# A change to a kernel

A Trainium2 kernel in Tile. Each change is traced through the code before it is run; then its result is given, and at the end why.

## The inputs

From the reference program:

~~~python
D_MODEL = 1024
BATCH = 1
SEQ = 512
DEPTH = 1
GRID_W = 64
CTX_LEN = 256
RMS_EPS = 1e-6
D_MIX = 2 * D_MODEL
HEAD_DIM = 64
SSD_WIDTH = D_MIX // 2
SSD_HEADS = SSD_WIDTH // HEAD_DIM
SSD_GROUPS = 4
SSD_HPG = SSD_HEADS // SSD_GROUPS
SSD_STATE = 128
SSD_CONV = 5
SSD_CHUNK = 128
SSD_CONV_DIM = SSD_WIDTH + 2 * SSD_GROUPS * SSD_STATE
HY_WIDTH = D_MIX - SSD_WIDTH
HY_HEADS = HY_WIDTH // HEAD_DIM
HY_ORDER = 2
HY_SHORT = 3
HY_EMB = 33
HY_BANDS = (HY_EMB - 1) // 2
HY_HIDDEN = 64
HY_TARGET = 1e-2
HY_FAST_DECAY = 0.3
HY_SLOW_DECAY = 1.5
HY_MAX_DECAY = math.log(HY_TARGET) / HY_FAST_DECAY
HY_MIN_DECAY = math.log(HY_TARGET) / HY_SLOW_DECAY
PEER_HEADS = 8
PEER_KEYS = 128
PEER_EXPERTS = PEER_KEYS * PEER_KEYS
PEER_TOPK = 16
PEER_DKEY = 256
PEER_BLOCK = 128
OFF_XBC = SSD_WIDTH
OFF_DT = OFF_XBC + SSD_CONV_DIM
OFF_HY = OFF_DT + 2 * SSD_HEADS
D_IN_PROJ = OFF_HY + (HY_ORDER + 1) * HY_WIDTH
DEPTH_2 = 2
N_EVEN = (DEPTH_2 + 1) // 2
N_ODD = DEPTH_2 // 2
def setup_inputs(seed=0):
    out = dict(first_inputs(seed))
    for name, value in second_inputs(seed + 1).items():
        if name != "x":
            out[name + "_2"] = value
    return out
def setup_inputs(seed=0):
    import zlib
    import numpy as np
    out = dict(_drawn_inputs(seed))
    spreads = {}
    factors = {'ssd_d': 2.803}
    for name, (base, spread) in spreads.items():
        noise = np.random.default_rng([zlib.crc32(name.encode()), seed]).standard_normal(out[name].shape)
        drawn = base * np.exp(spread * noise) if base else spread * noise
        out[name] = jnp.asarray(drawn.astype(out[name].dtype))
    for name, factor in factors.items():
        out[name] = (out[name] * factor).astype(out[name].dtype)
    return out
~~~

## The kernel

This version passes the check below. Parts that the changes do not touch are left out, as marked.

~~~python
# ... lines 1 to 4 stand in the diff
import concourse.tile as tile
from concourse import mybir
F32 = mybir.dt.float32
F32R = mybir.dt.float32r
BF = mybir.dt.bfloat16
I32 = mybir.dt.int32
U32 = mybir.dt.uint32
AF = mybir.ActivationFunctionType
OP = mybir.AluOpType
PSUM = bass.MemoryType.PSUM
DRAM = bass.MemoryType.DRAM
T = 512
TC = 256
D = 1024
STAGGER = 8
HALF = (slice(0, 256), slice(256, 512))
STEPS = 4 * (7 + 32)
NU = 56
def cm(v):
    v = np.asarray(v)
    n = -(-v.size // 128)
    o = np.zeros((n * 128,), v.dtype)
    o[:v.size] = v.ravel()
    return np.ascontiguousarray(o.reshape(n, 128).T)
def wlay(w, g=128, nch=1):
    k, n = w.shape
    kc = k // 128 // nch
    return np.ascontiguousarray(w.reshape(nch, kc, 128, n // g, g).transpose(3, 0, 2, 1, 4)).reshape(n // g * nch, 128, kc * g)
def pad_k(w, k):
    o = np.zeros((k, w.shape[1]), w.dtype)
    o[:w.shape[0]] = w
    return o
class Vecs:
    def __init__(self):
        self.cols, self.at, self.n = [], {}, 0
    def add(self, name, a):
        self.at[name] = (self.n, a.shape[1])
        self.n += a.shape[1]
        self.cols.append(a)
def f32r_round(a):
    b = np.ascontiguousarray(a.astype(np.float32)).view(np.uint32).astype(np.uint64)
    lsb = (b >> 12) & 1
    b = (b + 0x7FF + lsb) & 0xFFFFF000
    return b.astype(np.uint32).view(np.float32)
# ... lines 49 to 64 left out
def prep(inp):
# ... lines 66 to 107 left out
    a['pv'] = i['peer_v'][0].reshape(128, 128, 1024)
# ... lines 109 to 140 left out
    for at, x in parts:
        o[at:at + x.size, 0] = x
    return o
def prep2(a, i, v):
# ... lines 145 to 159 left out
    a['evout'] = wlay(i['ev_w_out_2'][0])
# ... lines 161 to 186 left out
    a['odout'] = wlay(i['od_w_out_2'][0])
# ... lines 188 to 195 left out
    same = (p[:, None] // 64) == (p[None, :] // 64)
# ... lines 197 to 200 left out
class Kern:
    def __init__(self, ctx, tc, ap, at, dbg=None):
        self.tc, self.nc, self.ap, self.at, self.dbg = tc, tc.nc, ap, at, dbg or {}
# ... lines 204 to 221 left out
    def v(self, name, j=None, n=1):
        s, w = self.at[name]
        if j is None:
# ... lines 225 to 244 left out
    def weights(self, src, first, n, f, last=None, l_eng=None):
        fs = f if isinstance(f, list) else [f]
        for i in range(first, first + n, 2):
            m = min(2, first + n - i)
            w = [fs[(i + q) % len(fs)] for q in range(m)]
            raw = self.wp.tile([128, 2, max(fs)], F32, name='wraw', bufs=2)
# ... lines 251 to 254 left out
                    self.nc.sync.dma_start(raw[:, q, 0:w[q]], src[i + q, :, 0:w[q]])
            for q in range(m):
                if last is not None and i + q == first + n - 1:
                    yield self.split(last, raw[:, q, 0:w[q]], 'wx')
                else:
                    yield self.wsplit(raw[:, q, 0:w[q]], l_eng)
    def wsplit(self, raw, l_eng=None):
        self.wn += 1
        if self.we is not None and self.wn % 3 == 0:
            return self.split(self.we, raw, 'we', l_eng=l_eng)
        return self.split(self.wp, raw, 'wd', bufs=2, l_eng=l_eng)
    def dense(self, src, first, n, kt, movs, evac, chunks=None, g=128, head=0, tail=0, last=None, l_eng=None, early=(0, 0)):
        for _ in self.dense_steps(src, first, n, kt, movs, evac, chunks, g, head, tail, last, l_eng, early):
            pass
    def dense_steps(self, src, first, n, kt, movs, evac, chunks=None, g=128, head=0, tail=0, last=None, l_eng=None, early=(0, 0)):
        chunks = chunks or [kt]
        ws = self.weights(src, first * len(chunks), n * len(chunks), [c * g for c in chunks], last, l_eng)
        def by_halves(n, done):
            w = [[next(ws) for _ in chunks] for _ in range(n)]
            (m, xh, xl), = movs
            pss = [self.mmps() for _ in range(n)] if done is None else None
            for half in HALF:
                for i in range(n):
                    ps = pss[i] if pss else self.mmps()
                    k = 0
                    for kc, (h, l) in zip(chunks, w[i]):
                        for q in range(kc):
                            s = slice(q * g, q * g + g)
                            self.mm3(ps[0:g, half], h[:, s], l[:, s], xh(k)[:, half], xl(k)[:, half], k == 0, k == kt - 1)
                            k += 1
                    if done:
                        done(i, ps[:, half], half)
            return pss
        if head:
            for i, ps in enumerate(by_halves(head, None)):
                evac(first + i, [ps])
                yield
        if early[0]:
            (m, xh, xl), = movs
            w = [next(ws) for _ in range(early[0])]
            pss = [self.mmps() for _ in w]
            for ks in (range(early[1]), range(early[1], kt)):
                for i, ((h, l), ps) in enumerate(zip(w, pss)):
# ... lines 298 to 305 stand in the diff
            k = 0
            for kc in chunks:
                h, l = next(ws)
                for (m, xh, xl), ps in zip(mv, pss):
                    for q in range(kc):
                        s = slice(q * g, q * g + g)
                        self.mm3(ps[0:g, 0:m], h[:, s], l[:, s], xh(k + q), xl(k + q), k + q == 0, k + q == kt - 1)
                k += kc
            evac(t, pss)
            yield
        if tail:
            by_halves(tail, lambda i, ps, half: evac(first + n - tail + i, [ps], half))
            yield
    def softplus(self, pool, x, out, tmpname, p, n):
        nc = self.nc
        t = [pool.tile([128, n], F32, name=f'{tmpname}{j}') for j in range(4)]
        ax, e, r, q = (u[:p] for u in t)
        nc.scalar.activation(ax, x, AF.Abs)
        nc.scalar.activation(e, ax, AF.Exp, scale=-1.0)
        nc.vector.tensor_scalar(r, e, 2.0, None, op0=OP.add)
        nc.vector.reciprocal(r, r)
        nc.vector.tensor_mul(e, e, r)
        nc.vector.tensor_mul(r, e, e)
        nc.vector.tensor_scalar(q, r, 2.0 / 15, 2.0 / 13, op0=OP.mult, op1=OP.add)
        for j in (11, 9, 7, 5, 3, 1):
            nc.vector.tensor_mul(q, q, r)
            nc.vector.tensor_scalar(q, q, 2.0 / j, None, op0=OP.add)
        nc.vector.tensor_mul(q, q, e)
        nc.vector.scalar_tensor_tensor(out, x, 0.0, q, op0=OP.max, op1=OP.add)
    def rstd_small(self, pool, ps, n, scale, eps, name):
        nc = self.nc
        v = pool.tile([128, n], F32, name=name + 'v')
        r = pool.tile([128, n], F32, name=name + 'r')
        t = pool.tile([128, n], F32, name=name + 't')
        nc.vector.tensor_scalar(v, ps, scale, eps, op0=OP.mult, op1=OP.add)
        nc.vector.tensor_scalar(r.bitcast(I32), v.bitcast(I32), -0.5, 1597463007.0, op0=OP.mult, op1=OP.add)
        for _ in range(3):
            nc.vector.tensor_mul(t, r, r)
            nc.vector.scalar_tensor_tensor(t, t, -0.5, v, op0=OP.mult, op1=OP.mult)
            nc.vector.scalar_tensor_tensor(r, t, 1.5, r, op0=OP.add, op1=OP.mult)
        return r
    def col_bcast(self, out, col, n):
        for c in range(n):
# ... lines 349 to 362 left out
            raw = self.wp.tile([128, 2, 1024], F32, name='wraw', bufs=2)
# ... lines 364 to 376 left out
    def ssd_rows(self, pool, fl, fc):
        nc = self.nc
        with self.tc.tile_pool(name='sr', bufs=1) as tp:
            raw = self.wp.tile([128, 2, 256], F32, name='wraw', bufs=2)
# ... lines 381 to 404 left out
            for dst, mf, mb in ((cum, self.le, self.ge), (rem, self.gt, self.lt)):
# ... lines 406 to 408 left out
                pv = ps[:, 0:192].rearrange('p (d c h) -> p c d h', d=2, c=6)
                dv = dst.rearrange('p c (d h) -> p c d h', d=2)
                if dst is cum:
                    nc.scalar.copy(dv, pv)
                else:
                    nc.scalar.activation(dv, pv, AF.Exp)
# ... lines 415 to 435 left out
    def conv(self, tp, ps, n, taps, bias, name, bufs=3):
# ... lines 437 to 448 left out
    def ssd_group(self, g, tp, R, more, got, mod):
# ... lines 450 to 459 left out
        def scaled(tab, c, d, name, bufs, eng=nc.gpsimd):
            o = tp.tile([128, 4, 64], F32, name=name, bufs=bufs)
            w = R[tab][:, c, 16 * d + 4 * g:16 * d + 4 * g + 4]
            eng.tensor_mul(o, xT(c), w[:, :, None].to_broadcast([128, 4, 64]))
# ... lines 464 to 466 left out
        for i in range(6):
            for d in range(2):
# ... lines 469 to 477 left out
                pv = ps[:, 0:256].rearrange('p (h d) -> p h d', h=4)
                if prev[d] is None:
                    nc.scalar.copy(new, pv)
                else:
                    dc = R['dec'][:, c, 16 * d + 4 * g:16 * d + 4 * g + 4]
                    nc.gpsimd.tensor_mul(new, prev[d], dc[:, :, None].to_broadcast([128, 4, 64]))
                    nc.vector.tensor_add(new, new, pv)
# ... lines 485 to 494 left out
        pv = ps.rearrange('p (c l) -> p c l', c=4)
        CBu = tp.tile([128, 4, 128], F32, name='CBu')
        CBl = tp.tile([128, 4, 128], F32, name='CBl')
        nc.vector.tensor_mul(CBu, pv, self.le[:, None, :].to_broadcast([128, 4, 128]))
        nc.vector.tensor_mul(CBl, pv, self.ge[:, None, :].to_broadcast([128, 4, 128]))
# ... lines 500 to 557 left out
    def ssd(self, tp, fl, fc, mod):
# ... lines 559 to 562 left out
        def evac(t, pss):
# ... lines 564 to 579 left out
        proj = self.dense_steps(self.ap['win'], 0, 24, 8, lambda t: [ml, mc] if t % 6 < 3 else [ml], evac)
        R = self.ssd_rows(tp, fl, fc)
        for _ in range(4):
# ... lines 583 to 586 left out
    def phase_a(self):
# ... lines 588 to 591 left out
        with tc.tile_pool(name='fl', bufs=1) as flp:
            with tc.tile_pool(name='fc', bufs=1) as fcp:
                self.mod(self.cst)
                with tc.tile_pool(name='xin', bufs=1) as xp, tc.tile_pool(name='hf', bufs=1) as hf:
# ... lines 596 to 600 left out
                    x = xp.tile([128, 8, T], F32, name='x')
                    c = xp.tile([128, 8, TC], F32, name='ctx')
                    sl, sc = Stat(self, xp, x, 1e-6, False), Stat(self, xp, c, 1e-6, False, ('csq', 'cqa', '', ''), n=TC)
                    for i in range(5):
# ... lines 605 to 609 left out
                        for _ in range(2 if i in (2, 3) else 1):
# ... lines 611 to 621 left out
                    for _ in filters:
                        pass
                with tc.tile_pool(name='ss', bufs=1) as ss:
                    self.ssd(ss, fl, fc, mod)
            with tc.tile_pool(name='hy', bufs=1) as hy:
# ... lines 627 to 641 left out
    def dft(self, tp, dst, src, cs):
        for _ in self.dft_steps(tp, dst, src, cs):
            pass
# ... lines 645 to 661 left out
    def long_conv(self, tp, u, K, out):
# ... lines 663 to 665 left out
        for half in range(2):
# ... lines 667 to 672 left out
            pv = ps.rearrange('p (i c) -> p i c', i=2)
            nc.scalar.copy(uh[:, o], pv)
            nc.vector.tensor_sub(ul[:, o], pv, uh[:, o].bitcast(F32))
            yield
        U = tp.tile([128, 2, 2, 512], F32, name='hyU', bufs=2)
# ... lines 678 to 681 left out
        K = K()
        uc, us, kc, ks = U[:, :, 0], U[:, :, 1], K[:, :, 0], K[:, :, 1]
        t2 = [tp.tile([128, 2, 512], F32, name=f'hyp{i}') for i in range(2)]
        nc.vector.tensor_mul(Y[:, :, 0], uc, kc)
        nc.gpsimd.tensor_mul(t2[0], us, ks)
        nc.vector.tensor_mul(Y[:, :, 1], uc, ks)
# ... lines 688 to 692 left out
        V = tp.tile([128, 2, 2, 512], F32, name='hyU', bufs=2)
# ... lines 694 to 741 left out
    def hy_filters(self, tp):
# ... lines 743 to 747 left out
        def transform(n, fh, fo):
            for cs in range(2):
                K = tp.tile([128, 2, 512], F32, name='hyK', bufs=2)
                yield from self.dft_steps(tp, K, lambda lt, cs: (fh[lt][:, cs], fo[lt][:, cs]), cs)
# ... lines 752 to 754 left out
        for n in range(8):
# ... lines 756 to 786 left out
            for _ in last:
                pass
            last = transform(n, fh, fo)
            yield
        for _ in last:
            pass
    def hy_chain(self, tp, s, u, K):
        nc = self.nc
        y = []
        yield from self.long_conv(tp, [u[s, 0, j] for j in range(2)], lambda: K[s, 0], y)
        pv = lambda a: a.rearrange('p (j e) -> p e j', e=2)
        po = lambda a: a.rearrange('p (e j) -> p e j', e=2)
        z = []
        for j in range(2):
            t1 = tp.tile([128, T], F32, name='hyt1', bufs=2)
            nc.vector.scalar_tensor_tensor(pv(t1), pv(u[s, 0, j]), self.v('hfb0', 2 * s + j), po(y[j]), op0=OP.mult, op1=OP.add)
# ... lines 803 to 807 left out
        for _ in range(3):
            yield
        y = []
        yield from self.long_conv(tp, z, lambda: K[s, 1], y)
        pst = self.mmps('sa', 2)
        for j in range(2):
            t1 = tp.tile([128, T], F32, name='hyt1', bufs=2)
            nc.vector.scalar_tensor_tensor(pv(t1), pv(z[j]), self.v('hfb1', 2 * s + j), po(y[j]), op0=OP.mult, op1=OP.add)
# ... lines 816 to 833 left out
    def hyena(self, tp, flp, fl, mod):
# ... lines 835 to 837 left out
        def evac(t, pss):
# ... lines 839 to 845 left out
        proj = self.dense_steps(self.ap['win'], 24, 24, 8, [(T, lambda k: fl[0][:, k], lambda k: fl[1][:, k])], evac, l_eng=nc.gpsimd)
        load_K(0, 0)
        for _ in range(6):
            next(proj)
        chains = [self.hy_chain(tp, s, u, K) for s in range(4)]
        tiles = {**{g: 1 for g in (5, 8, 31, 33, 36, 38)}, **{10 * p + g: 1 for p in (1, 2) for g in (1, 2, 4, 5, 7, 8)}}
        mix = self.mix_ssd(tp, flp)
        for g in range(60):
# ... lines 854 to 861 left out
            for _ in range(tiles.get(g, 0)):
# ... lines 863 to 867 left out
        for _ in mix:
            pass
    def mix_ssd(self, tp, flp):
# ... lines 871 to 880 left out
        def evac(t, pss):
# ... lines 882 to 885 left out
        for _ in self.dense_steps(ap['wout'], 0, 8, 8, [(T, lambda k: oh[:, k], lambda k: ol[:, k])], evac):
            yield
            yield
    def phase_b(self, r, xp):
        nc, tc, ap = self.nc, self.tc, self.ap
        self.WD = self.dram.tile([128, 16, 128, 32], F32, name='WD')
        with self.tc.tile_pool(name='wo', bufs=1) as wo:
# ... lines 893 to 900 left out
            st = Stat(self, wo, r, 1e-6, False, bufs=4)
            def evac(t, pss, s=slice(None)):
                t -= 8
                nc.vector.scalar_tensor_tensor(r[:, t, s], pss[0], self.M[:, 16 + t, 0:1], r[:, t, s], op0=OP.mult, op1=OP.add)
                st.tile(t, s)
            self.dense(ap['wout'], 8, 8, 8, [(T, lambda k: oh[k], lambda k: ol[k])], evac, tail=3)
# ... lines 907 to 909 left out
            f2 = st.halves(xp, gain, self.M[:, 24:32, 0])
        self.peer_select(f2)
        with self.tc.tile_pool(name='pd', bufs=1) as pd:
            st = Stat(self, pd, r, 1e-6, False)
            self.peer_dense(pd, f2, r, st)
            return st.halves(xp, self.v('final_norm'), None, True, 4.0 ** 0.25)
    def peer_select(self, f2):
        nc, tc, ap = self.nc, self.tc, self.ap
        mov = [(T, lambda k: f2[0][:, k], lambda k: f2[1][:, k])]
        self.geD = self.dram.tile([NU, 128, T], F32, name='geD')
        with self.tc.tile_pool(name='pk', bufs=1) as pk:
# ... lines 921 to 925 left out
            V = [pk.tile([128, 16, 16], F32, name=f'tkV{t}') for t in range(4)]
            I = [pk.tile([128, 16, 16], U32, name=f'tkI{t}') for t in range(4)]
            def evac(j, pss):
# ... lines 929 to 941 left out
            self.dense(ap['wq'], 0, 16, 8, mov, evac, head=3, l_eng=nc.gpsimd)
            steps = self.routing(pk, V, I, eT, io)
            for b, ge in self.peer_act(pk, f2, 0, NU):
# ... lines 945 to 947 left out
                for _ in range(-(-STEPS // NU)):
                    next(steps, None)
            for _ in steps:
                pass
            if 'eT' in self.dbg:
                self.out_dbg('eT', eT)
    def routing(self, tp, V, I, eT, io):
        nc = self.nc
        for t in range(4):
            yield from self.topk(tp, V[t], I[t], eT, t, io)
# ... lines 958 to 978 left out
        If = tp.tile([128, 8, 2, 16], F32, name='tkIf', bufs=2)
# ... lines 980 to 1037 left out
    def peer_dense(self, pd, f2, r, st):
# ... lines 1039 to 1043 left out
        for grp in order:
            W = pd.tile([128, 16, J, 32], F32, name='pW', bufs=2)
            nc.sync.dma_start(W, self.WD[:, :, J * grp:J * grp + J, :])
            tail = 3 if grp == order[-1] else 0
# ... lines 1048 to 1061 left out
            for i in range(0, J, 2):
                raw = self.wp.tile([128, 2, 1024], F32, name='wraw', bufs=2)
                nc.sync.dma_start(raw, ap['pv'][J * grp + i:J * grp + i + 2].rearrange('t p f -> p t f'))
# ... lines 1065 to 1070 left out
            early = [self.mmps() for _ in range(3)]
            for d in range(3):
                product(early[d], d, slice(0, T), range(J - 1))
            for n, half, d in [(0, slice(0, T), d) for d in range(8 - tail)] + [(1, h, d) for h in HALF for d in range(8 - tail, 8)]:
                ps = early[d] if d < 3 else self.mmps()[:, half]
# ... lines 1076 to 1080 left out
                if grp == order[-1]:
# ... lines 1082 to 1084 left out
                    st.tile(d, half if n else slice(None))
    def run(self, out):
        with self.tc.tile_pool(name='wp', bufs=1) as self.wp:
            self.phase_a()
            with self.tc.tile_pool(name='xp', bufs=1) as xp:
                self.we = xp
                r = xp.tile([128, 8, T], F32, name='r')
                x = self.phase_b(r, xp)
                self.phase_c(x, r, xp, out)
    def ffn(self, n, l, x, r, norm):
        nc = self.nc
        with self.tc.tile_pool(name='ffn', bufs=1) as fp:
            hid, gate = [], [None]
            def evac(t, pss):
                if t % 2 == 0:
                    gate[0] = fp.tile([128, T], F32, name='fg', bufs=2)
                    nc.scalar.activation(gate[0], pss[0], AF.Silu)
                else:
                    g = gate[0]
                    nc.vector.tensor_mul(g, g, pss[0])
                    hid.append(self.split(fp, g, f'fh{t}'))
            self.dense(self.ap[f'wi{n}{l}'], 0, 44, 8, [(T, lambda k: x[0][:, k], lambda k: x[1][:, k])], evac, head=3)
            st = Stat(self, fp, r, 1e-5, True)
            def evac2(t, pss, s=slice(None)):
                nc.vector.scalar_tensor_tensor(r[:, t, s], pss[0], 0.5, r[:, t, s], op0=OP.mult, op1=OP.add)
                st.tile(t, s)
            self.dense(self.ap[f'wo{n}{l}'], 0, 8, 22, [(T, lambda k: hid[k][0], lambda k: hid[k][1])], evac2, [8, 8, 6], tail=1, last=fp)
            return norm(st)
    def phase_c(self, x, r, xp, out):
        nc = self.nc
        for l in range(2):
            def norm(j):
                last = l == 1 and j == 2
                return lambda st: st.halves(xp, self.v(f'lg{l}{j}'), self.v(f'lb{l}{j}'), True, None if last else 4.0 ** 0.25, out if last else None)
            x = self.ffn(1, l, x, r, norm(0))
            self.out_dbg(f'a{l}', r)
            x = self.even(x, r, norm(1)) if l == 0 else self.odd(x, r, xp, norm(1))
            self.out_dbg(f'b{l}', r)
            x = self.ffn(2, l, x, r, norm(2))
            self.out_dbg(f'c{l}', r)
    def causal_conv(self, tp, ps, taps, bias, name, bufs):
        nc = self.nc
        k = len(taps)
        acc = tp.tile([128, T], F32, name=name, bufs=bufs)
        nc.scalar.activation(acc, ps, AF.Identity, scale=taps[k - 1], bias=bias)
        for d in range(1, k):
            nc.vector.scalar_tensor_tensor(acc[:, d:], ps[:, 0:T - d], taps[k - 1 - d], acc[:, d:], op0=OP.mult, op1=OP.add)
        return acc
    def mix_out(self, w, kt, yh, yl, r, st):
        nc = self.nc
# ... lines 1135 to 1141 stand in the diff
        with self.tc.tile_pool(name='ev', bufs=1) as ev:
            yh, yl = [None] * 8, [None] * 8
            rg = self.rglru(ev, mov, yh, yl)
            next(rg)
            G = self.ml_gates(ev, mov)
            qk, vT, so = [], [], []
            def evac(t, pss):
                ps = pss[0]
                if t < 8:
                    acc = self.causal_conv(ev, ps, [self.v(f'mcw{j}', t) for j in range(4)], self.v('mcb', t), 'mlc', 2)
                    o = ev.tile([128, T], F32, name=f'mlq{t}')
                    nc.scalar.activation(o, acc, AF.Sigmoid)
                    nc.vector.tensor_mul(o, o, acc)
                    qk.append(o)
                elif t < 12:
                    vc = ev.tile([128, T], F32, name='mlc', bufs=2)
                    nc.scalar.copy(vc, ps)
                    pt = self.mmps('sb', 2)
                    for c in range(4):
                        nc.tensor.transpose(pt[:, c * 128:c * 128 + 128], vc[:, c * 128:c * 128 + 128], self.ident)
                    o = ev.tile([128, 4, 128], F32, name=f'mlvT{t}')
                    nc.scalar.copy(o.rearrange('p a b -> p (a b)'), pt)
                    vT.append(o)
                else:
                    o = ev.tile([128, T], F32, name=f'mlo{t}')
                    nc.scalar.activation(o, ps, AF.Sigmoid)
                    so.append(o)
            proj = self.dense_steps(ap['evin'], 0, 16, 8, mov, evac)
            for t in range(12):
                next(proj)
                next(rg, None)
            for _ in rg:
                pass
            for h in (0, 2):
                den = self.mmps('sa', 2)
                hs = [self.ml_head(ev, G, qk[h + i], qk[4 + h + i], vT[h + i], h + i, i, den) for i in range(2)]
                n = [None] * 2
                for c in range(5):
                    for i in range(2):
                        n[i] = next(hs[i])
                next(proj)
                rd = ev.tile([64, T], F32, name='mlrd', bufs=2)
                nc.scalar.activation(rd, den[0:64], AF.Abs)
                nc.vector.tensor_tensor(rd, rd, G['e4'][:, h // 2], op=OP.max)
                nc.vector.reciprocal(rd, rd)
                ts = [self.ml_norm(ev, n[i], rd, h + i, i, so, yh, yl) for i in range(2)]
# ... lines 1188 to 1197 stand in the diff
        wg = tp.tile([128, 2, 4, 128], F32, name='rgw')
        nc.sync.dma_start(wg.rearrange('p a b c -> p (a b c)'), ap['rgw'])
        nl = tp.tile([128, 4], F32, name='rgl')
        sp = tp.tile([128, 4], F32, name='rglp')
        nc.vector.tensor_scalar(nl, self.v('rlam'), -1.0, None, op0=OP.mult)
        self.softplus(tp, nl, sp, 'rgsp', 128, 4)
        nc.vector.tensor_scalar(sp, sp, 4.0, None, op0=OP.mult)
        us, gs = [], []
        def evac(t, pss):
            j = t - 16
            if j < 4:
                us.append(self.causal_conv(tp, pss[0], [self.v(f'rcw{q}', j) for q in range(4)], self.v('rcb', j), f'rgu{j}', 1))
            else:
                g = tp.tile([128, T], F32, name=f'rgg{j - 4}')
                nc.scalar.copy(g, pss[0])
                gs.append(g)
        proj = self.dense_steps(ap['evin'], 16, 8, 8, mov, evac, head=3)
        for _ in range(4):
            next(proj)
        ta = []
        for j in range(4):
            next(proj)
            u = us[j]
            pr = self.mmps('sa', 2)
            nc.tensor.matmul(pr, wg[:, 0, j], u, start=True, stop=True)
            pi = self.mmps('sb', 2)
            nc.tensor.matmul(pi, wg[:, 1, j], u, start=True, stop=True)
            a = tp.tile([128, T], F32, name='rga', bufs=4)
            nc.scalar.activation(a, pr, AF.Sigmoid, bias=self.v('rba', j))
            i = tp.tile([128, T], F32, name='rgi')
            nc.scalar.activation(i, pi, AF.Sigmoid, bias=self.v('rbx', j))
            nc.scalar.activation(a, a, AF.Tanh, scale=sp[:, j:j + 1])
            nc.vector.tensor_mul(u, u, i)
            ta.append(a)
        yield
        root = []
        for j in range(4):
            root.append(tp.tile([128, T], F32, name=f'mln{j}'))
            nc.scalar.activation(root[j], ta[j], AF.Sqrt)
        for g in gs:
            nc.scalar.activation(g, g, AF.Gelu_apprx_tanh)
        for j in range(4):
            q, b = ta[j], root[j]
# ... lines 1241 to 1248 left out
            yh[j] = tp.tile([128, T], F32, name=f'rgg{j}').bitcast(F32R)
            yl[j] = tp.tile([128, T], F32R, name=f'evyL{j}')
            nc.scalar.copy(yh[j], h)
            nc.vector.tensor_sub(yl[j], h, yh[j].bitcast(F32))
            yield
    def ml_gates(self, tp, mov):
        nc, ap = self.nc, self.ap
        raw = self.wp.tile([128, 2, 512], F32, name='wraw', bufs=2)
# ... lines 1257 to 1259 left out
        for k in range(8):
            s = slice(k * 64, k * 64 + 64)
            self.mm3(ps[0:64], h[:, s], l[:, s], mov[0][1](k), mov[0][2](k), k == 0, k == 7)
# ... lines 1263 to 1297 left out
    def ml_head(self, tp, G, q, k, vT, h, i, den):
        nc = self.nc
        mb = tp.tile([128, T], F32, name='mlmb', bufs=2)
        self.row_bcast(mb, G['d'][0], h, 1, 128)
        pn = self.mmps('sb', 2)
        for c in range(4):
# ... lines 1304 to 1306 left out
            w = tp.tile([128, T], F32, name='mlw', bufs=2)
# ... lines 1308 to 1321 left out
        yield n
    def ml_norm(self, tp, n, rd, h, i, so, yh, yl):
        nc = self.nc
        tag = ('sa', 'sb')[i]
        pb = self.mmps(tag, 2)
        nc.tensor.matmul(pb, self.ident[0:64, 32 * i:32 * i + 1].to_broadcast([64, 128]), rd, start=True, stop=True)
        nc.vector.tensor_mul(n, n, pb)
        yield
        pm = self.mmps(tag, 2)
        nc.tensor.matmul(pm, self.ones, n, start=True, stop=True)
        nc.vector.scalar_tensor_tensor(n, pm, -1.0 / 128, n, op0=OP.mult, op1=OP.add)
        sq = tp.tile([128, T], F32, name='mlw', bufs=2)
        nc.scalar.activation(sq, n, AF.Square)
        yield
        pst = self.mmps(tag, 2)
        for c in range(4):
            nc.tensor.matmul(pst[:, c:c + 1], sq[:, c * 128:c * 128 + 128], self.ones[:, 0:1], start=True, stop=True)
        rs = self.rstd_small(tp, pst[:, 0:4], 4, 1.0 / 128, 1e-6, f'mlr{i}')
        yield
        pb = self.mmps(tag, 2)
        self.col_bcast(pb, rs, 4)
        nc.vector.scalar_tensor_tensor(n, n, self.v('mng', h), pb, op0=OP.mult, op1=OP.mult)
        nc.vector.tensor_mul(n, n, so[h])
        yh[4 + h], yl[4 + h] = (tp.tile([128, T], F32, name=f'mlq{h + o}').bitcast(F32R) for o in (0, 4))
        nc.scalar.copy(yh[4 + h], n)
        nc.vector.tensor_sub(yl[4 + h], n, yh[4 + h].bitcast(F32))
    def odd(self, x, r, xp, norm):
        nc, tc, ap = self.nc, self.tc, self.ap
        mov = [(T, lambda k: x[0][:, k], lambda k: x[1][:, k])]
        with tc.tile_pool(name='od', bufs=1) as od:
            y = od.tile([128, 8, T], F32, name='ody')
            c2 = od.tile([128, 1664], F32, name='cst2')
            nc.sync.dma_start(c2, ap['cst2'])
            self.same, self.same_le = c2[:, 0:128], c2[:, 128:256]
            self.lev = [c2[:, 256 + 128 * j:384 + 128 * j] for j in range(7)]
            self.start64 = c2[:, 1152:1664]
            self.swap = od.tile([128, 128], F32, name='swap')
            nc.vector.tensor_copy(self.swap[:, 0:64], self.ident[:, 64:128])
            nc.vector.tensor_copy(self.swap[:, 64:128], self.ident[:, 0:64])
            self.mask2 = od.tile([128, 2, 128], F32, name='mask2')
            nc.vector.tensor_copy(self.mask2[:, 0], self.lt)
            nc.vector.tensor_copy(self.mask2[:, 1], self.le)
            with tc.tile_pool(name='rk', bufs=1) as rk:
# ... lines 1365 to 1373 stand in the diff
        pst = self.mmps()
        for c in range(4):
            nc.tensor.matmul(pst[:, 2 * c:2 * c + 2], sq[:, c * 128:c * 128 + 128], self.gsel, start=True, stop=True)
        if clamp:
            v = tp.tile([128, 8], F32, name=name + 'c')
            nc.vector.tensor_scalar(v, pst[:, 0:8], eps, None, op0=OP.max)
            r = self.rstd_small(tp, v, 8, 1.0, 0.0, name)
        else:
            r = self.rstd_small(tp, pst[:, 0:8], 8, scale, eps, name)
        if meanwhile:
            meanwhile()
        rb = tp.tile([128, 8, 64], F32, name=name + 'b')
        nc.vector.tensor_copy(rb, r[:, :, None].to_broadcast([128, 8, 64]))
        pb = self.mmps()
        for c in range(4):
            nc.tensor.matmul(pb[:, c * 128:c * 128 + 128], rb[:, 2 * c:2 * c + 2].rearrange('p a b -> p (a b)'), self.ident, start=True, stop=True)
        return pb
    def rwkv(self, tp, mov, y):
        nc, ap = self.nc, self.ap
        V = self.v
        lora = y[:, 7]
        nc.sync.dma_start(lora, ap['lora'])
        omu = tp.tile([128, 13], F32, name='omu')
        nc.vector.tensor_scalar(omu, V('rmu'), -1.0, 1.0, op0=OP.mult, op1=OP.add)
        got = {}
        def shift(ps, q, acc):
            nc.scalar.activation(acc, ps, AF.Identity, scale=omu[:, q:q + 1])
            nc.vector.scalar_tensor_tensor(acc[:, 1:], ps[:, 0:T - 1], V('rmu', q), acc[:, 1:], op0=OP.mult, op1=OP.add)
            return acc
        def evac(t, pss):
            if t == 0:
                lo = shift(pss[0], 12, y[:, 6])
                nc.scalar.activation(lo[0:32], lo[0:32], AF.Tanh)
                nc.scalar.activation(lo[64:128], lo[64:128], AF.Sigmoid)
                got['lo'] = lo
            else:
                j, part = divmod(t - 1, 3)
                got[j, part] = shift(pss[0], 4 * part + j, y[:, 4] if (j, part) == (1, 0) else tp.tile([128, T], F32, name='rk' + 'rkv'[part], bufs=(1, 2, 2)[part]))
        proj = self.dense_steps(ap['odin'], 0, 13, 8, mov, evac, head=3)
        next(proj)
        lo = got['lo']
        D = {}
        prep = lambda j: self.rwkv_prep(tp, j, proj, got, lora, lo, y[:, 5], D)
        for _ in prep(0):
            pass
        done, tails = [0, 0], []
        heads = [None, None]
        nxt, step = prep(1), 0
        ws = self.weights(ap['odin'], 13, 4, 1024)
        pv = []
        ahead = [self.gla_values(ws, mov, tag, pv) for tag in ('sa', 'sb')]
        while done[1] < 4:
            for hp in range(2):
                if heads[hp] is None and done[hp] < 4 and (hp == 0 or step >= STAGGER):
                    j = done[hp]
                    if j not in D:
                        for _ in nxt:
                            pass
                    if hp == 0:
                        nxt = prep(j + 1) if j < 3 else self.gla_decays(tp, mov, y)
                        gate = False
                    heads[hp] = self.rwkv_head(tp, hp, *D[j], y[:, j])
                if heads[hp] is not None and next(heads[hp], 0) == 0:
# ... lines 1437 to 1446 left out
            step += 1
            if done[0] == 4:
                next(ahead[0], None)
        for _ in ahead[0]:
            pass
        meanwhile = lambda: [next(ahead[1], None) for _ in range(3)]
        meanwhile()
        for _ in self.rwkv_tail(tp, 3, got[3, 2], lora, lo, tp.tile([128, T], F32, name='rkd'), y[:, 3], meanwhile):
            meanwhile()
        for _ in ahead[1]:
            pass
        return pv
    def rwkv_prep(self, tp, j, proj, got, lora, lo, spare, D):
        nc = self.nc
        kap = math.exp(-0.5)
        V = self.v
        more = (lambda: next(proj)) if j == 0 else (lambda: None)
        for _ in range((3, 0, 2, 2)[j]):
# ... lines 1465 to 1537 left out
        nc.tensor.matmul(pr, self.same, r, start=True, stop=True)
        nc.vector.tensor_mul(v, v, pr)
        D[j] = KR, BK, TM, lks
    def rwkv_tail(self, tp, j, v, lora, lo, spare, yt, meanwhile=None):
        nc, V = self.nc, self.v
        pm = self.mmps()
        nc.tensor.matmul(pm, self.same, yt, start=True, stop=True)
# ... lines 1545 to 1555 left out
    def rwkv_head(self, tp, hp, KR, BK, TM, lks, yt):
# ... lines 1557 to 1619 left out
        py = self.mmps(tag, 2)
        mm(py, self.swap[ra], KR[ra, 1], start=True, stop=True)
# ... lines 1622 to 1641 left out
        G = H[:, 0]
        for c in range(1, 4):
# ... lines 1644 to 1646 left out
            p1 = self.mmps()
            mm(p1[rb, 0:64], Mx[rb, c], G[rb], start=True, stop=True)
            Gn = tp.tile([128, 64], F32, name=f'rkG{hp}', bufs=2)
            nc.vector.scalar_tensor_tensor(Gn[rb], p1[rb, 0:64], lks[rb, c:c + 1], H[rb, c], op0=OP.mult, op1=OP.add)
            G = Gn
            yield
        nc.vector.tensor_copy(yt[ra], py[ra])
    def gla_decays(self, tp, mov, y):
        nc, ap = self.nc, self.ap
        V = self.v
        t = lambda name: tp.tile([128, T], F32, name=name)
        raw = self.wp.tile([128, 2, 512], F32, name='wraw', bufs=2)
        nc.sync.dma_start(raw[:, 0], ap['odgd'][0])
        h, l = self.wsplit(raw[:, 0])
        gB = t('rka')[0:16, 0:256]
        nc.sync.dma_start(gB, ap['glagB'])
        yield
        ps = self.mmps()
        for k in range(8):
            s = slice(k * 64, k * 64 + 64)
            self.mm3(ps[0:64], h[:, s], l[:, s], mov[0][1](k), mov[0][2](k), k == 0, k == 7)
        gd = t('rksg')[0:16]
        nc.scalar.copy(gd, ps[0:16])
        yield
        for j in range(2):
            pz = self.mmps()
            nc.tensor.matmul(pz, gB[:, j * 128:j * 128 + 128], gd, start=True, stop=True)
            z = t('rkr')
            nc.vector.tensor_scalar(z, pz, V('ggb', j), -1.0, op0=OP.add, op1=OP.mult)
            yield
            e = t('rkkk')
            nc.scalar.activation(e, z, AF.Abs)
            nc.scalar.activation(e, e, AF.Exp, scale=-1.0)
            nc.scalar.activation(e, e, AF.Ln, bias=1.0)
            yield True
            nc.vector.scalar_tensor_tensor(z, z, 0.0, e, op0=OP.max, op1=OP.add)
            nc.vector.tensor_tensor_scan(y[:, 5 - j], self.start64, z, 0.0, op0=OP.mult, op1=OP.add)
            yield
    def gla_values(self, ws, mov, tag, out):
        w = [next(ws) for _ in range(2)]
        pss = [self.mmps(tag, 2) for _ in w]
        for k in range(8):
            for (h, l), ps in zip(w, pss):
                s = slice(k * 128, k * 128 + 128)
# ... lines 1691 to 1697 stand in the diff
        bc, dl = [y[:, 5], y[:, 4]], []
        for j in range(2):
            d = tp.tile([128, 8], F32, name=f'gld{j}')
            nc.scalar.activation(d, ch8(bc[j])[:, :, 63], AF.Exp, scale=-1.0 / 16)
            dl.append(d)
        qd, ki, kd, vT, og = [None] * 2, [None] * 2, [None] * 2, [], []
        def tmaj(src, name):
            pt = self.mmps('sb', 2)
            for c in range(4):
                nc.tensor.transpose(pt[:, c * 128:c * 128 + 128], src[:, c * 128:c * 128 + 128], self.ident)
            o = tp.tile([128, 4, 128], F32, name=name)
            nc.scalar.copy(o.rearrange('p a b -> p (a b)'), pt)
            return o
        def evac(t, pss):
            q, ps = t - 17, pss[0]
            if q < 2:
                e = tp.tile([128, T], F32, name=f'glq{q}')
                nc.scalar.activation(e, bc[q], AF.Exp, scale=-1.0 / 16)
                nc.vector.scalar_tensor_tensor(e, ps, 0.125, e, op0=OP.mult, op1=OP.mult)
                qd[q] = e
            elif q < 4:
                j = q - 2
                e = tp.tile([128, T], F32, name=f'glk{j}')
                nc.scalar.activation(e, bc[j], AF.Exp, scale=1.0 / 16)
                nc.vector.tensor_mul(e, e, ps)
                ki[j] = e
                w = tp.tile([128, T], F32, name='glz')
                nc.vector.tensor_sub(ch8(w), ch8(bc[j]), ch8(bc[j])[:, :, 63:64].to_broadcast([128, 8, 64]))
                nc.scalar.activation(w, w, AF.Exp, scale=1.0 / 16)
                nc.vector.tensor_mul(w, w, ps)
                kd[j] = tmaj(w, f'glkd{j}')
            else:
                o = tp.tile([128, T], F32, name=f'glo{q}')
                nc.scalar.activation(o, ps, AF.Silu)
                og.append(o)
        proj = self.dense_steps(ap['odin'], 17, 8, 8, mov, evac)
        next(proj)
        for q, ps in enumerate(pv):
            w = tp.tile([128, T], F32, name='glw', bufs=4)
            nc.scalar.copy(w, ps)
            pv[q] = w
        for q in range(4):
            if q < 3:
                next(proj)
            vT.append(tmaj(pv[q], f'glv{q}'))
        for j in range(4):
            h, l = self.split(tp, y[:, j], f'oy{j}')
            yh.append(h)
            yl.append(l)
# ... lines 1747 to 1770 left out
                    nc.tensor.matmul(ps[:, o], ki[j][rows, o], qd[j][rows, o], start=True, stop=True)
                P[h] = tp.tile([128, 4, 128], F32, name='glP', bufs=4)
                nc.vector.tensor_mul(P[h], ps.rearrange('p (c t) -> p c t', c=4), self.same_le[:, None, :].to_broadcast([128, 4, 128]))
                yield
        s1, s2 = states(), scores()
        for i in range(7):
            next(s1)
            next(s2, None)
            if i in (1, 4):
                next(proj)
        def head(h):
            j, rows = h // 2, slice(64 * (h % 2), 64 * (h % 2) + 64)
            tag = ('sa', 'sb')[h % 2]
            po = self.mmps(tag, 2)
            for c in range(4):
                o = slice(c * 128, c * 128 + 128)
                nc.tensor.matmul(po[:, o], vT[h][:, c], P[h][:, c], start=True, stop=False, skip_group_check=True)
                for q in range(2):
                    n = 2 * c + q
                    if n:
                        s = slice(n * 64, n * 64 + 64)
                        nc.tensor.matmul(po[:, s], St[j][rows, n - 1], qd[j][rows, s], start=False, stop=True, skip_group_check=True)
            yt = y[:, 4 + h]
            nc.scalar.copy(yt, po)
            yield
            pm = self.mmps(tag, 2)
            nc.tensor.matmul(pm, self.ones, yt, start=True, stop=True)
            nc.vector.scalar_tensor_tensor(yt, pm, -1.0 / 128, yt, op0=OP.mult, op1=OP.add)
            sq = tp.tile([128, T], F32, name='glP', bufs=4)
            nc.scalar.activation(sq, yt, AF.Square)
            yield
            pst = self.mmps(tag, 2)
            for c in range(4):
                nc.tensor.matmul(pst[:, c:c + 1], sq[:, c * 128:c * 128 + 128], self.ones[:, 0:1], start=True, stop=True)
            rs = self.rstd_small(tp, pst[:, 0:4], 4, 1.0 / 128, 1e-5, f'glr{h % 2}')
            yield
            pb = self.mmps(tag, 2)
            self.col_bcast(pb, rs, 4)
            nc.vector.scalar_tensor_tensor(yt, yt, V('gng', h), pb, op0=OP.mult, op1=OP.mult)
            nc.vector.tensor_mul(yt, yt, og[h])
            nc.scalar.copy(xh[:, 4 + h], yt)
            nc.vector.tensor_sub(xl[:, 4 + h], yt, xh[:, 4 + h].bitcast(F32))
            yh.append(xh[:, 4 + h])
            yl.append(xl[:, 4 + h])
# ... lines 1815 to 1826 stand in the diff
        self.sqs, self.todo, self.eng = {}, [], eng or K.nc.gpsimd
    def t(self, i, bufs):
        return self.tp.tile([128, self.n], F32, name=self.names[i], bufs=bufs)
    def square(self, k, s):
        nc = self.K.nc
        if k not in self.sqs:
            self.sqs[k] = self.t(0, self.bufs)
        sq = self.sqs[k]
        nc.scalar.activation(sq[:, s], self.r[:, k, s], AF.Square)
        if k == 1:
            self.qa = self.t(1, 2 if self.names[1] == self.names[2] else 1)
            self.eng.tensor_add(self.qa, self.sqs[0], sq)
        elif 1 < k < 7:
            self.eng.tensor_add(self.qa[:, s], self.qa[:, s], sq[:, s])
    def tile(self, k, s=slice(None)):
        K, nc, r = self.K, self.K.nc, self.r
        if not self.mean:
            self.square(k, s)
        else:
            if k == 1:
                self.sa = self.t(2, 2 if self.names[1] == self.names[2] else 1)
                self.eng.tensor_add(self.sa, r[:, 0], r[:, 1])
                pm = K.mmps('sa', 2)
                nc.tensor.matmul(pm, K.ones256, self.sa, start=True, stop=True)
                c = self.t(3, 1 if self.names[3] == 'nmc' else 2)
                nc.scalar.copy(c, pm)
                for j in range(8):
                    nc.vector.tensor_sub(r[:, j], r[:, j], c)
                self.square(0, s)
                self.square(1, s)
            elif k == 2:
                pass
            elif k == 3:
                self.eng.tensor_add(self.sa, r[:, 2], r[:, 3])
            elif 3 < k < 7:
                self.eng.tensor_add(self.sa[:, s], self.sa[:, s], r[:, k, s])
            if k > 1:
                self.square(k, s)
        if k == 7 and s != slice(None):
            self.todo.append(self.scale(s))
    def scale(self, s):
        K, nc, r, tp = self.K, self.K.nc, self.r, self.tp
        t0, t1 = s.start or 0, s.stop or self.n
        nc4, h = (t1 - t0) // 128, f'{t0}_{t1}'
# ... lines 1871 to 1896 left out
    def halves(self, xp, gain, shift, keep=False, alpha=None, out=None):
# ... lines 1898 to 1900 left out
        h, l = (None if out is not None else xp.tile([128, 8, self.n], F32R, name=q) for q in ('xH', 'xL'))
        for s, pb, pm in self.todo:
            F, lag = {}, 1 if keep or self.bufs > 3 else 0
            for i in range(11):
                if i < 8:
                    F[i] = r[:, i, s] if keep else self.t(0, self.bufs)[:, 0:s.stop - s.start]
                    if shift is None:
# ... lines 1908 to 1911 left out
                if shift is not None and 0 <= k < 8:
# ... lines 1913 to 1915 left out
                k = i - (lag if shift is None else 2 * lag)
                if out is not None:
                    if k in (3, 7):
                        nc.sync.dma_start(out.rearrange('p (a b) -> p a b', a=8)[:, k - 3:k + 1, s], r[:, k - 3:k + 1, s])
                elif 0 <= k < 8:
                    nc.scalar.copy(h[:, k, s], F[k])
                    eng = nc.gpsimd if self.mean or k % 2 == 0 else nc.vector
                    eng.tensor_sub(l[:, k, s], F[k], h[:, k, s].bitcast(F32))
        if alpha is not None:
# ... lines 1925 to 1927 left out
def kernel(**inputs):
    import concourse.bacc as bacc
    from concourse.bass_utils import run_bass_kernel_spmd
    arr, at = prep(inputs)
# ... lines 1932 to 1944 left out
~~~

## The check

Each version is built for the chip and then run in the instruction-level simulator with its race detector on. The run must end, and the outputs must be finite and agree with the reference within bounds. A version can fail by a data race, a semaphore race, a deadlock, NaN or inf, wrong values, a read of memory that it has not written, or a refusal by the build. The simulator fills memory that was never written with NaN and refuses most reads of bytes that still belong to an earlier tile. Tile gives a tile its slot at its first write; tiles of one tag take their slots in the order in which the code first writes them, while other ready work may be reordered; a deadlock over slots is found when the kernel is built. The race detector takes semaphore waits and drains, with what follows from them, as order. Queue order serves between TensorE's matmuls and transposes, except in the row-tile case below; on another engine it does not order a compute instruction's write after an earlier compute instruction's read, whatever the distance. It also counts as data races, when nothing orders them, two engines on one PSUM bank and 32-partition quadrant, reads included; two matmuls from different row tiles of one tiling mode into one bank and quadrant; and two Pool instructions in which different Q7 cores both read or both write the same 16 partitions, the cores being counted from each operand's start partition. A wait on an engine's compute instruction covers its earlier compute instructions. Most reads of SBUF or PSUM bytes last written under another tensor's name are refused, padding included.

## Change 1, to the kernel above

~~~diff
--- before.py
+++ after.py
@@ -1,4 +1,5 @@
 import math
+from itertools import islice
 from contextlib import ExitStack
 import numpy as np
 import concourse.bass as bass
@@ -298,8 +299,11 @@
                     for k in ks:
                         s = slice(k * g, k * g + g)
                         self.mm3(ps, h[:, s], l[:, s], xh(k), xl(k), k == 0, k == kt - 1)
+                        if not ks[0]:
+                            yield
                     if ks[0]:
                         evac(first + i, [ps])
+                        yield
         for t in range(first + head + early[0], first + n - tail):
             mv = movs(t) if callable(movs) else movs
             pss = [self.mmps() for _ in mv]
@@ -1135,7 +1139,7 @@
         def evac(t, pss, s=slice(None)):
             nc.vector.tensor_add(r[:, t, s], r[:, t, s], pss[0])
             st.tile(t, s)
-        self.dense(self.ap[w], 0, 8, kt, [(T, lambda k: yh[k], lambda k: yl[k])], evac, tail=3, early=(3, kt // 2))
+        return self.dense_steps(self.ap[w], 0, 8, kt, [(T, lambda k: yh[k], lambda k: yl[k])], evac, tail=3, early=(3, kt // 2))
     def even(self, x, r, norm):
         nc, tc, ap = self.nc, self.tc, self.ap
         mov = [(T, lambda k: x[0][:, k], lambda k: x[1][:, k])]
@@ -1188,10 +1192,16 @@
                 for step in range(4):
                     for t in ts:
                         next(t, None)
+                        for _ in range(2 if h and step else 0):
+                            next(early, None)
                     if step == 0:
                         next(proj)
-            st = Stat(self, ev, r, 1e-5, True, ('mlw', 'mlmb', 'mlmb', 'mlc'), eng=nc.vector)
-            self.mix_out('evout', 8, yh, yl, r, st)
+                        if not h:
+                            st = Stat(self, ev, r, 1e-5, True, ('mlw', 'mlmb', 'mlmb', 'mlc'), eng=nc.vector)
+                            out = self.mix_out('evout', 8, yh, yl, r, st)
+                            early = islice(out, 12)
+            for _ in out:
+                pass
             return norm(st)
     def rglru(self, tp, mov, yh, yl):
         nc, ap = self.nc, self.ap
@@ -1365,9 +1375,11 @@
                 pv = self.rwkv(rk, mov, y)
             with self.tc.tile_pool(name='gl', bufs=1) as gl:
                 yh, yl = [], []
-                self.gla(gl, mov, y, xp, pv, yh, yl)
                 st = Stat(self, gl, r, 1e-5, True, eng=nc.vector)
-                self.mix_out('odout', 8, yh, yl, r, st)
+                out = self.mix_out('odout', 8, yh, yl, r, st)
+                self.gla(gl, mov, y, xp, pv, yh, yl, out)
+                for _ in out:
+                    pass
                 return norm(st)
     def group_stat(self, tp, sq, n2, scale, eps, name, clamp=False, meanwhile=None):
         nc = self.nc
@@ -1691,7 +1703,7 @@
                 self.mm3(ps, h[:, s], l[:, s], mov[0][1](k), mov[0][2](k), k == 0, k == 7)
             yield
         out += pss
-    def gla(self, tp, mov, y, xp, pv, yh, yl):
+    def gla(self, tp, mov, y, xp, pv, yh, yl, out):
         nc, ap = self.nc, self.ap
         V = self.v
         ch8 = lambda u: u.rearrange('p (c t) -> p c t', c=8)
@@ -1815,12 +1827,15 @@
         for _ in range(2):
             next(proj)
         xh, xl = (xp.tile([128, 8, T], F32R, name=n) for n in ('xH', 'xL'))
+        steps = islice(out, 12)
         for pair in ((0, 1), (2, 3)):
             hs = [head(h) for h in pair]
-            i = 0
             while hs:
-                hs = [h for h in hs if next(h, 0) is None]
-                i += 1
+                for h in hs[:]:
+                    if next(h, 0) == 0:
+                        hs.remove(h)
+                    for _ in range(2 if pair[0] else 1):
+                        next(steps, None)
 class Stat:
     def __init__(self, K, tp, r, eps, mean, names=('nsq', 'nqa', 'nsa', 'nmc'), n=T, bufs=2, eng=None):
         self.K, self.tp, self.r, self.eps, self.mean, self.names, self.n, self.bufs = K, tp, r, eps, mean, names, n, bufs
~~~

### Trace

1. Hunks in order.
   - Import: `islice`.
   - `dense_steps`: the `early` block gains a yield after every first-pass `mm3` and after each early `evac`.
   - `mix_out`: returns the generator instead of draining it through `dense`.
   - `even`: makes `st`, `out` and `early = islice(out, 12)` inside the head loop, takes steps of it between `ml_norm` steps, drains `out` after.
   - `odd`: makes `st` and `out` before `gla` and passes `out` in.
   - `gla`: new parameter; the head loop is rewritten and takes up to 12 steps.
   - Touched resources: default-tag PSUM tiles (three held longer), weight tags `wraw`, `wd`, `we`, and the operand lists `yh`, `yl`.

2. Generator mechanics. `mix_out` has no `yield` of its own; it defines `evac` and returns `dense_steps(...)`, whose body starts at the first `next`. With kt = 8, `early=(3, kt // 2)` is (3, 4). The passes are `range(0, 4)` and `range(4, 8)`. `if not ks[0]: yield` fires in the first pass only: 3 tiles x 4 k = 12 yields. The twelfth stands after i=2, k=3. `islice(out, 12)` stops at 12 without taking a thirteenth, and `out` stays referenced by `even` and `odd`. Resuming then enters `range(4, 8)`. Each later `evac(first + i, [ps])` comes once, followed by tiles 3 and 4, then `tail=3` for 5 to 7. All eight outputs are covered, and `st.tile` sees k in order 0 to 7.

3. Other callers of `early`: `dense` loops over the generator and the default is `(0, 0)`, so extra yields reach nobody else.

4. Operands in `even`. Does any of the 12 steps read `yh[k]` that is still `None`? The steps use k = 0..3. Those are set in `rglru` (`yh[j] = tp.tile(... f'rgg{j}')`, then `nc.scalar.copy(yh[j], h)` and the `yl[j]` subtraction), and `for _ in rg: pass` ends before `for h in (0, 2)`. Entries 4..7 are set in `ml_norm`'s last part. After h=2, step 3, both generators have run their fourth `next`, past three yields, so 6 and 7 are set before `for _ in out`. The lambda looks up the list at call time and the list objects are the same.

5. Counts in `even`. `early` is bound in the h=0, step 0 branch, before h=2 uses it. At h=0, `range(2 if h and step else 0)` is empty, and at h=2, step 0, also. Steps 1, 2, 3 with two `ts` and two each give 12. `proj` takes 12 in the first loop, then one per h before `ml_norm` and one per h at step 0: 16 of 16. The last one is at h=2, step 0, before the first `early` step, so no projection tile needs a default PSUM slot or a weight slot while `early` holds its own.

6. PSUM in `even`. Three default-tag tiles are held from h=2, step 1. What else asks for that tag before the drain? `ml_norm` uses `self.mmps(tag, 2)` with 'sa' or 'sb' only, and `col_bcast` writes the tile given to it. `ml_head` has given its last value `n` already. The tag's buffer count is left out. The parent's `early` block took the same three at once and `peer_dense` takes three plus another, so at least four is consistent. No slot cycle appears: the banks wait for the evacuations of finished projection tiles.

7. Weights. Three `next(ws)` need three split pairs. `wsplit` puts every third in `we`, others in `wd` with `bufs=2`; any three consecutive counts give two `wd` and one `we`. Does another weight split fall between their first write and last read? In `even`, `rglru`, `ml_gates` and `proj` are all finished by then. In `gla`, step 9 shows the same. `raw` is two tiles of `wraw`: the second is kept for its q=1 half, as tile 3 takes it after the early block. The next raw tile takes the slot of the first, whose two splits are issued. The `wn` phase is unaltered, since no other split moved across these.

8. Stat creation earlier: `__init__` as printed stores fields; `self.t` makes tiles only in `square`, in `tile` and, when `keep` is false, in `halves`. Thus `mlw`, `mlmb` and `mlc` are first claimed by Stat in the drain, after `ml_norm` has issued its uses of `mlw`. The tag order is unchanged.

9. Operands and counts in `gla`. The loop `for j in range(4)` with `yh.append(h)` fills 0..3 before any head; `out` is first advanced in the head loop, so the empty lists at creation do no harm. `proj` is asked 1 + 3 + 2 + 2 = 8 times, all before `steps`, exhausting its eight tiles. Each head has three yields, thus four calls. Pair (0, 1) makes 8 calls with one step each: 8. Pair (2, 3) asks two each: 4 remain and are used up, then `next(steps, None)` returns None. No step with k ≥ 4 is reached before `xh[:, 4 + h]` is written.

10. Loop rewrite: a yielding head gives None, and `None == 0` is false; an ended one gives 0 and is removed while iteration runs over the copy `hs[:]`. Heads still append in order 0, 1, 2, 3, so `yh[4 + h]` matches.

11. PSUM in `gla`. Heads use 'sa' and 'sb', while early products use default-tag tiles. `po` carries `start=False` products from 64-row operands, and `skip_group_check=True`. Can an early `start=True` clear its bits? The Trainium skill's PSUM page limits the clear to the bank holding the output, and live tiles do not share a bank. The whole `po` sequence is also issued before that head's yield. The early products contract over all 128 rows into their own banks, so no new row-tile pair meets in one bank.

12. Old x. `xh, xl = xp.tile(... 'xH','xL')` is written only at a head's end, after all `proj` readers are issued; early products read `oy{j}` tiles, not the old x. The final `halves` writes come after the drain. New names `steps`, `out` and `early` meet no printed use in those functions; lines 1747 to 1770 are partly unseen.

13. Queue cycle? An early product in the TensorE queue waits for its weight splits, whose DMA and slots depend on earlier projection products. Nothing it awaits stands behind it: a head's later matmul is not a source for k < 4. Values keep the same accumulation order per bank.

14. Weighing. No certain fault was found. The riskiest new access is the early reads of `yh[0..3]` with three banks held across the heads. It is closed by the 12-step `islice`, by `proj` being exhausted first, and by the 'sa'/'sb' tags in the heads. Remaining doubt is in the unseen `mmps` and `split`. The forecast is that it passes.

Verdict before the run: it passes the check (chance of passing: 88 in 100).

### Result

The version passed the check.

## Why change 1 passed

A near version deadlocked:

~~~text
DeadlockException: Deadlock detected!
Tile wdH_24633 (needed by I-24635, InstTensorCopy from kernel.py::238) is waiting for a slot of tag 'wdH' (without tag= or offset=, a tile's tag is its name) of pool 'wp' (bufs=2); all of that tag's slots are held by wdH_24600, wdH_24604.
Tile wraw_24854 (needed by I-24855, InstDMACopy from kernel.py::253) is waiting for a slot of tag 'wraw' (without tag= or offset=, a tile's tag is its name) of pool 'wp' (bufs=2); all of that tag's slots are held by wraw_24559, wraw_24608.
If the tiles on a line above must be live at the same time, raise bufs= for their tag or give some of them another tag.
  line 1954, in kernel: with tile.TileContext(nc) as tc:
~~~

From that version to this one:

~~~diff
--- before.py
+++ after.py
@@ -1193,5 +1193,5 @@
                     for t in ts:
                         next(t, None)
-                        for _ in range(2 if h else 0):
+                        for _ in range(2 if h and step else 0):
                             next(early, None)
                     if step == 0:
~~~

The place closest to breaking is the weight slots in `even`. The first `early` step runs `w = [next(ws) for _ in range(early[0])]`, three splits: two in `wd` (`bufs=2`) and one in `we`. The two `wd` tiles stay live until the `range(4, 8)` pass, which reads `yh[4..7]`. `yh[7]` needs `so[3]`, made by the sixteenth and last `next(proj)`, at h=2, step 0. So that call's own weight split must come before the first `early` step. `range(2 if h and step else 0)` ensures this: steps start at step 1, with `proj` used up.

The near version had `range(2 if h else 0)`, so four steps ran inside step 0, before that `next(proj)`. Its message shows `wdH_24633` waiting while `wdH_24600` and `wdH_24604` hold both slots: likely the last projection split, behind the first two output weights. The held tiles wait for a pass that needs the projection's result, so the cycle closes. The `wraw` line fits: `wraw_24559` is likely the projection pair whose second half is unsplit, and `wraw_24608` the pair kept for output tile 3. The rule comes from the check's text and the message: a held slot is not given to a later tile, and one tag's tiles take slots in code order.

On a chip. No chip run of this version is shown, and a pass in the simulator leaves that open.

The trace in hindsight. The forecast was right. Step 5 decided it, with step 7: 12 + 2 + 2 = 16 calls exhaust `proj` at h=2, step 0, before any `early` step, so no projection split meets the three held weights. The near version's message confirms that hazard for `wd`, a tag that step 7 named, though neither step spelled out the cycle through `so[3]`. One false support in step 6: "`peer_dense` takes three plus another". There `early[0]` to `early[2]` come first in the loop order, and the fourth `self.mmps()` is asked afterwards, so four live at once is not required; "at least four" was a guess over the left-out `mmps`. Step 2 is also loose in "`st.tile` sees k in order 0 to 7": `tail=3` goes through `by_halves`, so tiles 5, 6 and 7 come once for the first half and then again for the second, as in the parent. The pass settles the doubts on `mmps` and `split` in the simulator. The other counts hold: 12 yields, 8 `gla` projection calls, 8 + 4 steps.

To carry over. When a generator that holds several weight tiles is started early, check that every other user of the same slot tags which feeds its later operands has already taken its last tile, down to the exact trip of the loop.
